# A change to a kernel

A Trainium2 kernel in Tile for eight cores. Each change is traced through the code before it is run; then its result is given, and at the end why.

## The reference

~~~python
import math
import jax, jax.numpy as jnp
from jax import lax
import numpy as np
D_MODEL = 2048
BATCH = 1
SEQ = 256
DEPTH = 1
MIX_WIDTH = D_MODEL
ATTN_WIDTH = MIX_WIDTH // 2
CONV_WIDTH = MIX_WIDTH - ATTN_WIDTH
HEAD_DIM = 128
N_HEADS = ATTN_WIDTH // HEAD_DIM
CONV_GROUP = 128
N_CONV_GROUPS = CONV_WIDTH // CONV_GROUP
CONV_K = 3
IN_WIDTH = 3 * ATTN_WIDTH + 3 * CONV_WIDTH
MOBA_BLOCK = 256
MOBA_TOPK = 3
Q_CHUNK = 32
D_FF = 5632
FFN_CONV_K = 3
EPS = 1e-6
NEG_INF = -1e30
kernel_name = "hybrid_moba_shortconv_convffn_block"
def rms_norm(x, g):
    x32 = x.astype(jnp.float32)
    y = x32 * lax.rsqrt(jnp.mean(x32 * x32, axis=-1, keepdims=True) + EPS)
    return (y * g.astype(jnp.float32)).astype(x.dtype)
def modulate(h, shift, scale):
    return h * (1.0 + scale[:, None, :]) + shift[:, None, :]
def causal_dwconv(x, w, b):
    K, C = w.shape
    y = lax.conv_general_dilated(
        x, w[:, None, :].astype(x.dtype), window_strides=(1,), padding=[(K - 1, 0)],
        dimension_numbers=("NWC", "WIO", "NWC"), feature_group_count=C)
    return y + b.astype(x.dtype)
def moba_attention(q, k, v):
    B, H, S, HD = q.shape
    s_pad = ((S + MOBA_BLOCK - 1) // MOBA_BLOCK) * MOBA_BLOCK
    pad = s_pad - S
    padw = ((0, 0), (0, 0), (0, pad), (0, 0))
    q = jnp.pad(q, padw)
    k = jnp.pad(k, padw)
    v = jnp.pad(v, padw)
    nb = s_pad // MOBA_BLOCK
    n_sel = min(MOBA_TOPK, nb)
    scale = 1.0 / math.sqrt(HD)
    kb = k.reshape(B, H, nb, MOBA_BLOCK, HD)
    vb = v.reshape(B, H, nb, MOBA_BLOCK, HD)
    kmean = jnp.mean(kb.astype(jnp.float32), axis=3)
    gate = jnp.einsum("bhsd,bhnd->bhsn", q.astype(jnp.float32), kmean)
    q_blk = jnp.arange(s_pad) // MOBA_BLOCK
    past = jnp.arange(nb)[None, :] < q_blk[:, None]
    gate = jnp.where(past[None, None], gate, NEG_INF)
    _, sel = lax.top_k(gate, n_sel)
    sel_valid = jnp.arange(n_sel)[None, :] < q_blk[:, None]
    base = (jnp.arange(B)[:, None] * H + jnp.arange(H)[None, :]) * nb
    flat_sel = sel + base[:, :, None, None]
    kb_flat = kb.reshape(B * H * nb, MOBA_BLOCK, HD)
    vb_flat = vb.reshape(B * H * nb, MOBA_BLOCK, HD)
    nq = s_pad // Q_CHUNK
    q_ch = q.reshape(B, H, nq, Q_CHUNK, HD).transpose(2, 0, 1, 3, 4)
    sel_ch = flat_sel.reshape(B, H, nq, Q_CHUNK, n_sel).transpose(2, 0, 1, 3, 4)
    valid_ch = sel_valid.reshape(nq, Q_CHUNK, n_sel)
    ids = jnp.arange(nq)
    def step(args):
        qc, selc, validc, ci = args
        blk = (ci * Q_CHUNK) // MOBA_BLOCK
        k_own = lax.dynamic_index_in_dim(kb, blk, axis=2, keepdims=False)
        v_own = lax.dynamic_index_in_dim(vb, blk, axis=2, keepdims=False)
        qpos = ci * Q_CHUNK + jnp.arange(Q_CHUNK)
        kpos = blk * MOBA_BLOCK + jnp.arange(MOBA_BLOCK)
        s_own = jnp.einsum("bhqd,bhkd->bhqk", qc, k_own).astype(jnp.float32) * scale
        s_own = jnp.where((kpos[None, :] <= qpos[:, None])[None, None], s_own, NEG_INF)
        k_sel = kb_flat[selc]
        v_sel = vb_flat[selc]
        s_sel = jnp.einsum("bhqd,bhqnkd->bhqnk", qc, k_sel).astype(jnp.float32) * scale
        s_sel = jnp.where(validc[None, None, :, :, None], s_sel, NEG_INF)
        s_all = jnp.concatenate(
            [s_own, s_sel.reshape(B, H, Q_CHUNK, n_sel * MOBA_BLOCK)], axis=-1)
        p = jax.nn.softmax(s_all, axis=-1)
        p_own = p[..., :MOBA_BLOCK].astype(v.dtype)
        p_sel = p[..., MOBA_BLOCK:].reshape(B, H, Q_CHUNK, n_sel, MOBA_BLOCK).astype(v.dtype)
        return (jnp.einsum("bhqk,bhkd->bhqd", p_own, v_own)
                + jnp.einsum("bhqnk,bhqnkd->bhqd", p_sel, v_sel))
    out = lax.map(step, (q_ch, sel_ch, valid_ch, ids))
    out = out.transpose(1, 2, 0, 3, 4).reshape(B, H, s_pad, HD)
    return out[:, :, :S]
def setup_float32(seed: int = 0) -> dict:
    key = jax.random.key(0)
    ks = jax.random.split(key, 20)
    f32 = jnp.float32
    nrm = lambda k, shape, s: jax.random.normal(k, shape, f32) * s
    gain = lambda k, shape: 1.0 + 0.02 * jax.random.normal(k, shape, f32)
    return {
        "x": jax.random.normal(ks[0], (BATCH, SEQ, D_MODEL), f32),
        "c": jax.random.normal(ks[1], (BATCH, D_MODEL), f32),
        "w_ada": nrm(ks[2], (DEPTH, D_MODEL, 6 * D_MODEL), 0.5 * D_MODEL ** -0.5),
        "b_ada": nrm(ks[3], (DEPTH, 6 * D_MODEL), 0.02),
        "norm1_g": gain(ks[4], (DEPTH, D_MODEL)),
        "w_in": nrm(ks[5], (DEPTH, D_MODEL, IN_WIDTH), D_MODEL ** -0.5),
        "q_norm_g": gain(ks[6], (DEPTH, HEAD_DIM)),
        "k_norm_g": gain(ks[7], (DEPTH, HEAD_DIM)),
        "conv_w": nrm(ks[8], (DEPTH, CONV_K, CONV_WIDTH), CONV_K ** -0.5),
        "conv_b": nrm(ks[9], (DEPTH, CONV_WIDTH), 0.02),
        "attn_out_g": gain(ks[10], (DEPTH, ATTN_WIDTH)),
        "conv_out_g": gain(ks[11], (DEPTH, CONV_WIDTH)),
        "w_out": nrm(ks[12], (DEPTH, MIX_WIDTH, D_MODEL), MIX_WIDTH ** -0.5),
        "norm2_g": gain(ks[13], (DEPTH, D_MODEL)),
        "w_ffn_up": nrm(ks[14], (DEPTH, D_MODEL, 2 * D_FF), D_MODEL ** -0.5),
        "ffn_conv_w": nrm(ks[15], (DEPTH, FFN_CONV_K, 2 * D_FF), FFN_CONV_K ** -0.5),
        "ffn_conv_b": nrm(ks[16], (DEPTH, 2 * D_FF), 0.02),
        "w_ffn_down": nrm(ks[17], (DEPTH, D_FF, D_MODEL), D_FF ** -0.5),
    }
def reference_float32(x, c, w_ada, b_ada, norm1_g, w_in, q_norm_g, k_norm_g, conv_w, conv_b,
              attn_out_g, conv_out_g, w_out, norm2_g, w_ffn_up, ffn_conv_w, ffn_conv_b,
              w_ffn_down):
    B, S, D = x.shape
    for l in range(DEPTH):
        mod = jax.nn.silu(c) @ w_ada[l] + b_ada[l]
        sh1, sc1, g1, sh2, sc2, g2 = jnp.split(mod, 6, axis=-1)
        h = modulate(rms_norm(x, norm1_g[l]), sh1, sc1)
        proj = h @ w_in[l]
        q, k, v, gb, gc, xt = jnp.split(
            proj, [ATTN_WIDTH, 2 * ATTN_WIDTH, 3 * ATTN_WIDTH,
                   3 * ATTN_WIDTH + CONV_WIDTH, 3 * ATTN_WIDTH + 2 * CONV_WIDTH], axis=-1)
        q = rms_norm(q.reshape(B, S, N_HEADS, HEAD_DIM), q_norm_g[l]).transpose(0, 2, 1, 3)
        k = rms_norm(k.reshape(B, S, N_HEADS, HEAD_DIM), k_norm_g[l]).transpose(0, 2, 1, 3)
        v = v.reshape(B, S, N_HEADS, HEAD_DIM).transpose(0, 2, 1, 3)
        attn = moba_attention(q, k, v).transpose(0, 2, 1, 3).reshape(B, S, ATTN_WIDTH)
        conv = gb * causal_dwconv(gc * xt, conv_w[l], conv_b[l])
        mixed = jnp.concatenate(
            [rms_norm(attn, attn_out_g[l]), rms_norm(conv, conv_out_g[l])], axis=-1)
        x = x + g1[:, None, :] * (mixed @ w_out[l])
        h2 = modulate(rms_norm(x, norm2_g[l]), sh2, sc2)
        u = causal_dwconv(h2 @ w_ffn_up[l], ffn_conv_w[l], ffn_conv_b[l])
        u_gate, u_up = jnp.split(u, 2, axis=-1)
        ffn = (jax.nn.silu(u_gate) * u_up) @ w_ffn_down[l]
        x = x + g2[:, None, :] * ffn
    return x
_drawn_inputs = setup_float32
def setup_float32(seed=0):
    import zlib
    import numpy as np
    out = dict(_drawn_inputs(seed))
    spreads = {}
    factors = {'norm1_g': 7.366,
     'q_norm_g': 8.0,
     'k_norm_g': 8.0,
     'conv_b': 8.0,
     'attn_out_g': 8.0,
     'conv_out_g': 8.0,
     'norm2_g': 8.0,
     'ffn_conv_b': 8.0}
    for name, (base, spread) in spreads.items():
        noise = np.random.default_rng([zlib.crc32(name.encode()), seed]).standard_normal(out[name].shape)
        drawn = base * np.exp(spread * noise) if base else spread * noise
        out[name] = __import__('jax').numpy.asarray(drawn.astype(out[name].dtype))
    for name, factor in factors.items():
        out[name] = (out[name] * factor).astype(out[name].dtype)
    return out
def setup_inputs():
    return {k: jnp.asarray(v).astype(jnp.bfloat16) for k, v in setup_float32(0).items()}
def reference(**inputs):
    out = reference_float32(**{k: v.astype(jnp.float32) for k, v in inputs.items()})
    return jax.tree.map(lambda v: v.astype(jnp.bfloat16), out)
~~~

## The kernel

This version passes the check below. Parts that the changes do not touch are left out, as marked.

~~~python
from contextlib import ExitStack
import numpy as np
import concourse.bass as bass
from concourse import mybir
from concourse.masks import make_identity
MESH = ("core_a", "core_b", "hbm")
QUAD = ("core_b", "hbm")
BF = mybir.dt.bfloat16
F32 = mybir.dt.float32
F16 = mybir.dt.float16
ALU = mybir.AluOpType
ACTF = mybir.ActivationFunctionType
AX = mybir.AxisListType
ENG = mybir.EngineType
EPS = 1e-6
NEG = -1e30
IN_FLIGHT_US = 2.9
LN_SET = "natural_log_exp_and_others"
SILU_SET = "silu_and_others"
def input_shard_spec():
    return {
        "norm1_g": (None, MESH),
        "norm2_g": (None, MESH),
        "w_in": (None, None, "core_a"),
        "conv_w": (None, None, QUAD),
        "conv_b": (None, QUAD),
        "attn_out_g": (None, QUAD),
        "conv_out_g": (None, QUAD),
        "w_out": (None, None, MESH),
        "w_ffn_down": (None, MESH, None),
    }
def kernel(tc, ins, outs):
# ... lines 33 to 37 left out
    with ExitStack() as es:
# ... lines 39 to 46 left out
        def ct(shape, dt, name):
            return const.tile(shape, dt, name=name)
        def ps(name, dt=F32):
            return psum.tile([128, 512 if dt == F32 else 1024], dt, name=name, tag="ps")
        mm = nc.tensor.matmul
        def ts(eng, o, i, s1, s2=0.0, op0=ALU.mult, op1=ALU.bypass):
            return eng.tensor_scalar(out=o, in0=i, scalar1=s1, scalar2=s2, op0=op0, op1=op1)
        def tt(eng, o, a, b, op):
            return eng.tensor_tensor(out=o, in0=a, in1=b, op=op)
        def stt(o, a, s, b, op0=ALU.mult, op1=ALU.mult):
            return nc.vector.scalar_tensor_tensor(out=o, in0=a, scalar=s, in1=b, op0=op0, op1=op1)
        modg = ct([128, 8, 4], F32, "modg")
        ag_mix = [ct([128, 8, 256], BF, f"ag_mix{j}") for j in range(2)]
        ag_rows = ct([8, 512], BF, "ag_rows")
        ag_x2 = [ct([128, 8, 258], BF, f"ag_x2_{j}") for j in range(2)]
        ag_rows2 = ct([8, 512], BF, "ag_rows2")
        PIECES = [(0, 0, 128), (0, 128, 128), (1, 0, 64), (1, 64, 64), (1, 128, 64), (1, 192, 32), (1, 224, 32)]
# ... lines 64 to 98 left out
        def after(d, dep, why):
            tc.add_manual_dep(
                d.ins, dep.ins.name,
                mybir.DependencyInfo(mybir.DependencyClass.Sync, mybir.DependencyReason.DATA), reason=why)
        def load(o, i, us, gate=None):
            d = nc.sync.dma_start(out=o, in_=i)
            if gate is not None:
# ... lines 106 to 112 left out
            if dep is not None and len(bulk) >= 6:
                after(d, dep, "bulk window")
            bulk.append((d, us))
        wad = ins["w_ada"][0].rearrange("(p kt) (m r c) -> p kt m r c", p=128, m=6, r=8)
        wada = {}
        def load_ada(m, pool=None, gate=None, hs=range(4)):
            if m in wada:
                w = wada[m]
            elif pool is None:
                w = adap.tile([128, 16, 256], BF, name=f"wada{m}", tag="wada")
                w = [w[:, 0:8, :], w[:, 8:16, :]]
            else:
                w = [pool.tile([128, 8, 256], BF, name=f"wada{m}_{i}", tag="xb")[:] for i in range(2)]
            for h in hs:
                load(w[h // 2][:, (h % 2) * 4:(h % 2) * 4 + 4, :],
                     wad[:, h * 4:h * 4 + 4, m, bass.ds(pid, 1), :].rearrange("p k o c -> p k (o c)"), 0.8,
                     gate if h == hs[0] else None)
            wada[m] = w
        x_sb = [xbp.tile([128, 2048], BF, name=f"x_sb{t}", tag="xb") for t in range(2)]
# ... lines 132 to 135 left out
        w_in = bigp.tile([128, 16, 3, 256], BF, name="w_in", tag="big")
        win = ins["w_in"][0].rearrange("(kt p) (m a c) -> p kt m a c", p=128, m=3, a=4)
        def load_win(m, h, gate=None):
            load(w_in[:, h * 4:h * 4 + 4, m, :],
                 win[:, h * 4:h * 4 + 4, m, bass.ds(pid % 4, 1), :].rearrange("p k o c -> p k (o c)"), 0.8, gate)
# ... lines 141 to 149 left out
        nc.vector.memset(onesr[:], 1.0)
        ones1 = ct([128, 1], BF, "ones1")
        nc.vector.memset(ones1[:], 1.0)
        ones8b = ct([8, 128], BF, "ones8b")
        nc.vector.memset(ones8b[:], 1.0 / 2048)
# ... lines 155 to 162 left out
        z = [ct([128, 258], BF, f"z{j}") for j in range(2)]
        x2s = [ct([128, 258], BF, f"x2s{j}") for j in range(2)]
        for j in range(2):
            nc.vector.memset(z[j][:, 0:2], 0.0)
            nc.vector.memset(x2s[j][:, 256:258], 0.0)
        nc.gpsimd.affine_select(out=mask[:], in_=mask[:], compare_op=ALU.is_ge, fill=NEG,
                                base=0, pattern=[[-1, 128]], channel_multiplier=1)
        nc.gpsimd.affine_select(out=selA[:], in_=selA[:], compare_op=ALU.is_ge, fill=0.0,
                                base=3, pattern=[[0, 128]], channel_multiplier=-1)
        nc.gpsimd.affine_select(out=selC[:], in_=selC[:], compare_op=ALU.is_ge, fill=0.0,
                                base=-4, pattern=[[0, 128]], channel_multiplier=1)
        def rsqrt(dst, src, tmp, scale=1.0):
            nc.scalar.activation(out=tmp, in_=src, func=ACTF.Ln, bias=eps_t[0:src.shape[0]], scale=scale)
            nc.scalar.activation(out=dst, in_=tmp, func=ACTF.Exp, scale=-0.5)
        small = psum1.tile([128, 512], F32, name="small")
        silu_c = ct([128, 16], F32, "silu_c")
        silu_e = ct([128, 16], F32, "silu_e")
        silu_p = ct([128, 16, 2], BF, "silu_p")
        ts(nc.vector, silu_e[:], c_sb[:], -1.0, 80.0, ALU.mult, ALU.min)
        nc.scalar.activation(out=silu_e[:], in_=silu_e[:], func=ACTF.Exp)
        ts(nc.vector, silu_e[:], silu_e[:], 1.0, 0.0, ALU.add, ALU.bypass)
        nc.vector.reciprocal(out=silu_e[:], in_=silu_e[:])
        tt(nc.vector, silu_c[:], c_sb[:], silu_e[:], ALU.mult)
        nc.vector.tensor_copy(out=silu_p[:, :, 0], in_=silu_c[:])
        tt(nc.vector, silu_p[:, :, 1], silu_c[:], silu_p[:, :, 0], ALU.subtract)
        def warm(n):
            w = ps("warm")
            for _ in range(n):
                mm(w[:], lhsT=onesd[:], rhs=warm_src[:], start=True, stop=True)
        warm(11)
        ss1 = ct([128, 2], F32, "ss1")
        rs1 = ct([128, 2], F32, "rs1")
        xs = [xbp.tile([128, 2048], F16, name=f"xs{t}", tag="xb") for t in range(2)]
# ... lines 196 to 204 left out
        p2 = par[:, 0:16].rearrange("p (j m) -> p j m", j=2)
        mods = ct([128, 12], F32, "mods")
        def ada_w(m, kt, j):
            return wada[m][kt // 8][:, kt % 8, j * 128:(j + 1) * 128]
        def gemv_red(m):
            nc.vector.tensor_reduce(out=mods[:, 2 * m:2 * m + 2],
                                    in_=small[:, 4 * m:4 * m + 4].rearrange("p (j h) -> p j h", h=2),
                                    op=ALU.add, axis=AX.X)
        def gemv(m, red=True):
            for j in range(2):
                col = m * 2 + j
                for kt in range(16):
                    mm(small[:, 2 * col:2 * col + 2], lhsT=ada_w(m, kt, j),
                       rhs=silu_p[:, kt, :], start=(kt == 0), stop=(kt == 15))
            if red:
                gemv_red(m)
        XB = [(0, 4), (4, 8), (8, 9), (9, 13), (13, 16)]
        xTb = [psum.tile([128, b - a, 256], F16, name=f"xT{a}", tag="ps") for a, b in XB]
        def xT(kt):
            for n, (a, b) in enumerate(XB):
                if a <= kt < b:
                    return xTb[n][:, kt - a, :]
        def xtrans(t):
            for kt in range(16):
                nc.tensor.transpose(xT(kt)[:, t * 128:(t + 1) * 128], xs[t][:, kt * 128:(kt + 1) * 128], ident16[:])
        msend = ct([128, 4], F32, "msend")
        mtmp = ct([128, 4], F32, "mtmp")
        xtrans(0)
        warm(2)
        gemv(1)
        tt(nc.vector, mtmp[:, 0:2], mods[:, 2:4], p2[:, :, 1], ALU.add)
        stt(msend[:, 0:2], mtmp[:, 0:2], 1.0, p2[:, :, 6], ALU.add, ALU.mult)
        gemv0b = ps("gemv0b")
        def gemv0(kts):
            for kt in kts:
                for j, o in ((0, small[:, 0:2]), (1, gemv0b[:, 0:2])):
                    mm(o, lhsT=ada_w(0, kt, j), rhs=silu_p[:, kt, :], start=(kt == 0), stop=(kt == 15))
        xtrans(1)
        nc.vector.tensor_copy(out=r3[:, 704:768], in_=r3[:, 640:704])
        for j in range(2):
            nc.tensor.transpose(tp[:, 64 + 8 * j:72 + 8 * j], r1[:, j * 128:(j + 1) * 128], ident[0:8, 0:8])
        for i in range(5):
            nc.tensor.transpose(tp[:, 80 + 8 * i:88 + 8 * i], r3[:, i * 128:(i + 1) * 128], ident[0:8, 0:8])
        nc.tensor.transpose(tp[:, 120:128], r3[:, 640:768], ident[0:8, 0:8])
        par2 = ct([128, 64], F32, "par2")
        nc.vector.tensor_copy(out=par2[:], in_=tp[:, 64:128])
        p1 = par2[:, 0:16].rearrange("p (j q) -> p j q", j=2)
        p3 = par2[:, 16:64].rearrange("p (i q) -> p i q", q=8)
        gemv0(range(12))
        warm(1)
        gemv0(range(12, 16))
        for j, o in ((0, small[:, 0:2]), (1, gemv0b[:, 0:2])):
            gate_mod = nc.vector.tensor_reduce(out=mods[:, j:j + 1], in_=o, op=ALU.add, axis=AX.X)
        tt(nc.vector, msend[:, 2:4], mods[:, 0:2], p2[:, :, 0], ALU.add)
        groups = [list(range(8))]
        shared = [modg, *ag_mix, ag_rows, *ag_x2, ag_rows2, *rrecv, *fin, xrecv, g2recv]
        cc = es.enter_context(tc.collective(replica_groups=groups, shared_outs=[t[:] for t in shared],
                                            sems=9 + 2 * len(PIECES)))
        sems = iter(cc.sems)
        def bcast(dst, src, pat="R p f -> S p R f"):
            s = next(sems)
            n = cc.remote_dma_broadcast_einops(dst, src, remote_sem=s, repeat=pat)
            cc.wait_inc(s, n, acquire=[dst])
        bcast(modg[:], msend[:])
        warm(4)
        load_win(0, 3, gate_mod)
        for m in (1, 2):
            for h in range(4):
                load_win(m, h)
        x_own = ct([128, 2, 256], BF, "x_own")
        for t in range(2):
            nc.gpsimd.tensor_copy(out=x_own[:, t, :], in_=x_sb[t][:, bass.ds(pid_g * 256, 256)])
        w_out = ct([128, 16, 256], BF, "w_out")
        wo = ins["w_out"][0].rearrange("(r j p) c -> p j r c", p=128, j=2)
        for j in range(2):
            for h in range(2):
                load(w_out[:, j * 8 + h * 4:j * 8 + h * 4 + 4, :], wo[:, j, h * 4:h * 4 + 4, :], 0.8)
        load_ada(2)
        load_ada(4)
        load_ada(3, xbp, hs=())
        def load_ada3_part(lo, hi, gate=None):
            load(wada[3][0][:, lo:hi, :], wad[:, lo:hi, 3, bass.ds(pid, 1), :].rearrange("p k o c -> p k (o c)"),
                 0.2 * (hi - lo), gate)
        load_ada3_part(0, 4)
        gains = ct([128, 2, 2], F32, "gains")
        for b in range(2):
            ts(nc.vector, gains[:, b, :], p1[:, :, 4 + b], roles[:, b:b + 1])
        gsel = ct([128, 2], F32, "gsel")
        tt(nc.vector, gsel[:], gains[:, 0, :], gains[:, 1, :], ALU.add)
        gq = ct([128, 1], F32, "gq")
        ts(nc.vector, gq[:], p1[:, 0, 6:7], roles[:, 0:1], roles[:, 1:2], ALU.mult, ALU.add)
        hT = ct([128, 16, 256], F16, "hT")
        HORDER = [0, 9, 1, 10, 2, 3, 11, 4, 12, 5, 6, 13, 7, 14, 8, 15]
        for kt in HORDER:
            r, j = kt // 2, kt % 2
            if kt < 9:
                ts(nc.vector, hT[:, kt, :], xT(kt), modg[:, r, j:j + 1], modg[:, r, 2 + j:3 + j], ALU.mult, ALU.add)
            else:
                nc.scalar.activation(out=hT[:, kt, :], in_=xT(kt), func=ACTF.Identity,
                                     scale=modg[:, r, j:j + 1], bias=modg[:, r, 2 + j:3 + j])
        att_cm = tc.sbuf_pool(name="att", bufs=1)
        att = att_cm.__enter__()
        def at(shape, dt, name):
            return att.tile(shape, dt, name=name)
        qb = [ps(f"q{j}") for j in range(2)]
        kb = [ps(f"k{j}") for j in range(2)]
        vb = [ps(f"v{j}") for j in range(2)]
        kss = ps("kss")
        def proj(o, m, j, kts):
            for n in kts:
                kt = HORDER[n]
                mm(o[:, 0:256], lhsT=w_in[:, kt, m, j * 128:(j + 1) * 128], rhs=hT[:, kt, :],
                   start=(n == 0), stop=(n == 15))
        qsq = [at([128, 256], BF, f"qsq{j}") for j in range(2)]
# ... lines 319 to 325 left out
        S = [None, None]
# ... lines 327 to 341 left out
        BLK = ((0, 128), (128, 384))
        vp, cvp, ob = {}, {}, {}
        def scores(j):
            S[j] = s = ps(f"S{j}")
            mm(s[:, 0:128], lhsT=qg[j][:, 0:128], rhs=kn[j][:, 0:128], start=True, stop=False)
            mm(s[:, 0:128], lhsT=ident[:], rhs=mask[:], start=False, stop=True)
            mm(s[:, 128:384], lhsT=qg[j][:, 128:256], rhs=kn[j][:, 0:256], start=True, stop=False)
            mm(s[:, 256:384], lhsT=ident[:], rhs=mask[:], start=False, stop=True)
        def kstat(j):
            mm(kss[:, j * 256:(j + 1) * 256], lhsT=onesd[:], rhs=ksq[j][:], start=True, stop=True)
        def knorm_act(j):
            rsqrt(krs[j][:], kss[:, j * 256:(j + 1) * 256], krs[j][:])
        def knorm_dve(j):
            stt(kn[j][:], kb[j][:, 0:256], p1[:, 0, 7:8], krs[j][:])
        def smax(j):
            for b, (lo, hi) in enumerate(BLK):
                nc.vector.reduce_max(out=mx[:, 2 * j + b:2 * j + b + 1], in_=S[j][:, lo:hi], axis=AX.X)
            stt(nmx[:, 2 * j:2 * j + 2], mx[:, 2 * j:2 * j + 2], -1.0, rsqs[:, 2 * j:2 * j + 2])
        def sexp(j):
            for b, (lo, hi) in enumerate(BLK):
                c = slice(2 * j + b, 2 * j + b + 1)
                nc.scalar.activation(out=p_sb[j][:, lo:hi], in_=S[j][:, lo:hi], func=ACTF.Exp, bias=nmx[:, c],
                                     scale=rsqs[:, c], accum_out=psumr[:, c])
        def pnorm(j):
            nc.vector.reciprocal(out=rinv[:, 2 * j:2 * j + 2], in_=psumr[:, 2 * j:2 * j + 2])
            for b, (lo, hi) in enumerate(BLK):
                c = slice(2 * j + b, 2 * j + b + 1)
                ts(nc.vector, pn[j][:, lo:hi], p_sb[j][:, lo:hi], rinv[:, c])
        def zmul(j):
            tt(nc.vector, z[j][:, 2:258], v16[j][:], kb[j][:, 0:256], ALU.mult)
        def vtrans(j):
            vp[j] = ps(f"vp{j}", BF)
            for b in range(2):
                nc.tensor.transpose(vp[j][:, b * 128:(b + 1) * 128], v16[j][:, b * 128:(b + 1) * 128], ident[:])
        def ptrans(j):
            for i in range(3):
                nc.tensor.transpose(vp[j][:, 512 + i * 128:640 + i * 128], pn[j][:, i * 128:(i + 1) * 128], ident[:])
        def conv3(j):
            cvp[j] = ps(f"cvp{j}")
            for k in range(3):
                mm(cvp[j][:, 0:256], lhsT=dconv[:, j, k, :], rhs=z[j][:, k:k + 256], start=(k == 0), stop=(k == 2))
        def attn_out(j):
            ob[j] = ps(f"o{j}")
            mm(ob[j][:, 0:256], lhsT=vT[j][:, 0:128], rhs=pT_sb[j][:, 0:256], start=True, stop=False)
            mm(ob[j][:, 128:256], lhsT=vT[j][:, 128:256], rhs=pT_sb[j][:, 256:384], start=False, stop=True)
        def conv_val(j):
            stt(cv[j][:], cvp[j][:, 0:256], p1[:, j, 3:4], qgC[j][:], ALU.add, ALU.mult)
        def branch(j):
            stt(val[j][:], ob[j][:, 0:256], roles[:, 0:1], cv[j][:], ALU.mult, ALU.add)
        def mix_out(j):
            ts(nc.vector, mix[j][:], val[j][:], gsel[:, j:j + 1])
            bcast(ag_mix[j][:], mix[j][:])
            nc.scalar.activation(out=msq[j][:], in_=val[j][:], func=ACTF.Square)
        for n in range(16):
            for j in range(2):
                proj(qb[j], 0, j, (n,))
        for j in range(2):
            nc.scalar.activation(out=qsq[j][:], in_=qb[j][:, 0:256], func=ACTF.Square)
# ... lines 400 to 402 left out
        for j in range(2):
            for k in range(3):
                ts(nc.vector, dconv[:, j, k, :], ident[:], p1[:, j, k:k + 1])
        proj(kb[0], 1, 0, range(16))
        for j in range(2):
            for b in range(2):
                mm(small[:, 64 + 2 * j + b:65 + 2 * j + b], lhsT=qsq[j][:, b * 128:(b + 1) * 128], rhs=ones1[:],
                   start=True, stop=True)
        nc.scalar.activation(out=ksq[0][:], in_=kb[0][:, 0:256], func=ACTF.Square)
        rsqrt(rsq[:], small[:, 64:68], rsq[:], 1.0 / 128)
        ts(nc.vector, rsqs[:], rsq[:], sm_scale)
        proj(kb[1], 1, 1, range(6))
        kstat(0)
        knorm_act(0)
        knorm_dve(0)
        proj(kb[1], 1, 1, range(6, 16))
        nc.scalar.activation(out=ksq[1][:], in_=kb[1][:, 0:256], func=ACTF.Square)
        proj(vb[0], 2, 0, range(6))
        kstat(1)
        scores(0)
        knorm_act(1)
        smax(0)
        knorm_dve(1)
        sexp(0)
        proj(vb[0], 2, 0, range(6, 16))
        nc.scalar.copy(out=v16[0][:], in_=vb[0][:, 0:256])
        proj(vb[1], 2, 1, range(6))
        scores(1)
        pnorm(0)
        smax(1)
        zmul(0)
        vtrans(0)
        proj(vb[1], 2, 1, range(6, 11))
        nc.scalar.copy(out=vT[0][:], in_=vp[0][:, 0:256])
        ptrans(0)
        proj(vb[1], 2, 1, range(11, 16))
        sexp(1)
        nc.vector.tensor_copy(out=pT_sb[0][:], in_=vp[0][:, 512:896])
        nc.scalar.copy(out=v16[1][:], in_=vb[1][:, 0:256])
        conv3(0)
        attn_out(0)
        pnorm(1)
        zmul(1)
        vtrans(1)
        ptrans(1)
        nc.scalar.copy(out=vT[1][:], in_=vp[1][:, 0:256])
        nc.scalar.copy(out=pT_sb[1][:], in_=vp[1][:, 512:896])
        conv3(1)
        conv_val(0)
        branch(0)
        mix_out(0)
        attn_out(1)
        conv_val(1)
        branch(1)
        mix_out(1)
        warm(3)
        gemv(2, red=False)
        rows = ps("rows")
        for j in range(2):
            mm(rows[0:1, 0:256], lhsT=ones1[:], rhs=msq[j][:], start=(j == 0), stop=(j == 1))
        rows_sb = ct([1, 512], BF, "rows_sb")
        gate_mix = nc.vector.tensor_copy(out=rows_sb[:, 0:256], in_=rows[0:1, 0:256])
        tt(nc.vector, rows_sb[:, 256:512], rows[0:1, 0:256], rows_sb[:, 0:256], ALU.subtract)
        bcast(ag_rows[:], rows_sb[:], pat="R p f -> S (R p) f")
        gemv(4, red=False)
        gemv_red(2)
        gemv_red(4)
        xo_ps = ps("xo_ps", BF)
        for j in range(2):
            for t in range(2):
                nc.tensor.transpose(xo_ps[:, j * 256 + t * 128:j * 256 + (t + 1) * 128],
                                    x_own[:, t, j * 128:(j + 1) * 128], ident[:])
        xo = ct([128, 2, 256], F32, "xo")
        nc.scalar.copy(out=xo[:], in_=xo_ps[:, 0:512].rearrange("p (j t) -> p j t", j=2))
        att_cm.__exit__(None, None, None)
        work = es.enter_context(tc.sbuf_pool(name="work", bufs=2, reuse_waits="tile"))
        load_ada(3, gate=gate_mix, hs=(1, 2, 3))
        wu = ins["w_ffn_up"][0].rearrange("(r j p) (h s c) -> p j r h s c", p=128, j=2, h=2, s=8)
        w_upA = ct([128, 16, 2, 384], BF, "w_upA")
        w_upB = ct([128, 16, 2, 320], BF, "w_upB")
        def load_up(w, c0, cw, n, gate=None, lo=0, hi=4):
            q, h = n // 2, n % 2
            load(w[:, q * 4 + lo:q * 4 + hi, h, :],
                 wu[:, q // 2, (q % 2) * 4 + lo:(q % 2) * 4 + hi, h, bass.ds(pid, 1), c0:c0 + cw]
                 .rearrange("p r o c -> p r (o c)"), cw * (hi - lo) / 1280.0, gate)
        load_up(w_upA, 0, 384, 0)
        load_up(w_upA, 0, 384, 1)
        mg = ct([128, 8], F32, "mg")
        tt(nc.vector, mg[:, 0:2], mods[:, 4:6], p2[:, :, 2], ALU.add)
        tt(nc.vector, mtmp[:, 2:4], mods[:, 8:10], p2[:, :, 4], ALU.add)
        stt(mg[:, 2:4], mtmp[:, 2:4], 1.0, p2[:, :, 7], ALU.add, ALU.mult)
        gA = ct([128, 2], F32, "gA")
        tt(nc.vector, gA[:], mg[:, 0:2], mg[:, 2:4], ALU.mult)
        xoA = ct([128, 2, 256], F32, "xoA")
        for c in range(2):
            nc.scalar.activation(out=xoA[:, c, :], in_=xo[:, c, :], func=ACTF.Identity, scale=mg[:, 2 + c:3 + c])
        acc = [[ps(f"acc{b}{c}") for c in range(2)] for b in range(2)]
        def outproj(j, c, bs=range(2)):
            for b in bs:
                for q in range(4):
                    r = b * 4 + q
                    mm(acc[b][c][:, 0:256], lhsT=w_out[:, j * 8 + r, c * 128:(c + 1) * 128],
                       rhs=ag_mix[j][:, r, :], start=(j == 0 and q == 0), stop=(j == 1 and q == 3))
        outproj(0, 0)
        tot = ps("tot")
        for b, sel in ((0, selA), (1, selC)):
            for i in range(2):
                mm(tot[:, b * 256:(b + 1) * 256], lhsT=sel[:], rhs=ag_rows[:, i * 256:(i + 1) * 256],
                   start=(i == 0), stop=(i == 1))
        rsm = ct([128, 512], F32, "rsm")
        rsqrt(rsm[:], tot[:], rsm[:])
        gemv3b = ps("gemv3b")
        def gemv3(kts):
            for kt in kts:
                for j, o in ((0, small[:, 12:14]), (1, gemv3b[:, 0:2])):
                    mm(o, lhsT=ada_w(3, kt, j), rhs=silu_p[:, kt, :], start=(kt == 0), stop=(kt == 15))
        outproj(1, 0)
        gemv3(range(8))
        outproj(0, 1, (0,))
        gemv3(range(8, 16))
        outproj(0, 1, (1,))
        x2 = ct([128, 2, 256], F32, "x2")
        x2sq = ct([128, 2, 256], BF, "x2sq")
        us = []
        for c in range(2):
            ta = work.tile([128, 256], F16, name="ta")
            tb = work.tile([128, 256], F16, name="tb")
            tt(nc.vector, ta[:], acc[0][c][:, 0:256], rsm[:, 0:256], ALU.mult)
            tt(nc.vector, tb[:], acc[1][c][:, 0:256], rsm[:, 256:512], ALU.mult)
            g = tt(nc.vector, ta[:], ta[:], tb[:], ALU.add)
            us.append(ta)
            if c == 0:
                for i, o in ((0, small[:, 12:14]), (1, gemv3b[:, 0:2])):
                    stt(x2s[i][:, 256:257], o[:, 0:1], o[:, 1:2], p2[:, i, 3:4], ALU.add, ALU.add)
                outproj(1, 1)
                warm(6)
            g = stt(x2s[c][:, 0:256], ta[:], gA[:, c:c + 1], xoA[:, c, :], ALU.mult, ALU.add)
            if c == 0:
                gate_x2 = g
            bcast(ag_x2[c][:], x2s[c][:])
        for c in range(2):
            stt(x2[:, c, :], us[c][:], mg[:, c:c + 1], xo[:, c, :], ALU.mult, ALU.add)
            nc.scalar.activation(out=x2sq[:, c, :], in_=x2[:, c, :], func=ACTF.Square)
        for n in range(2, 8):
            load_up(w_upA, 0, 384, n, gate_x2 if n == 2 else None)
        for n in range(8):
            load_up(w_upB, 384, 320, n)
        pmix = ct([128, 4], F32, "pmix")
        wsum = ct([128, 12], F32, "wsum")
        nc.gpsimd.memset(wsum[:], 0.0)
        for h in range(2):
            dst = wsum[:, h * 6:h * 6 + 5]
            tt(nc.gpsimd, dst, p3[:, 0:5, 3 * h], p3[:, 0:5, 3 * h + 1], ALU.add)
            tt(nc.gpsimd, dst, dst, p3[:, 0:5, 3 * h + 2], ALU.add)
            pr = slice(64 * h, 64 * h + 64)
            dst = wsum[pr, 5:6]
            tt(nc.gpsimd, dst, p3[pr, 5:6, 3 * h], p3[pr, 5:6, 3 * h + 1], ALU.add)
            tt(nc.gpsimd, dst, dst, p3[pr, 5:6, 3 * h + 2], ALU.add)
            nc.gpsimd.tensor_copy(out=pmix[pr, 3:4], in_=p3[pr, 5, 6 + h:7 + h])
            nc.gpsimd.tensor_copy(out=pmix[pr, 0:3], in_=p3[pr, 5, 3 * h:3 * h + 3])
        uA = [ps(f"uA{i}") for i in range(6)]
        def upA(n, tiles=range(6)):
            for s in n:
                for i in tiles:
                    mm(uA[i][:, 0:257], lhsT=w_upA[:, s, i % 2, (i // 2) * 128:(i // 2 + 1) * 128],
                       rhs=ag_x2[s // 8][:, s % 8, 0:257], start=(s == 0), stop=(s == 15))
        rt2 = ps("rt2")
        rows2_sb = ct([1, 512], BF, "rows2_sb")
        rs2 = ct([128, 256], F32, "rs2")
        upA(range(0, 2))
        for c in range(2):
            mm(rt2[0:1, 0:256], lhsT=ones1[:], rhs=x2sq[:, c, :], start=(c == 0), stop=(c == 1))
        nc.vector.tensor_copy(out=rows2_sb[:, 0:256], in_=rt2[0:1, 0:256])
        tt(nc.vector, rows2_sb[:, 256:512], rt2[0:1, 0:256], rows2_sb[:, 0:256], ALU.subtract)
        bcast(ag_rows2[:], rows2_sb[:], pat="R p f -> S (R p) f")
        x2hi = ct([128, 2, 256], BF, "x2hi")
        x2lo = ct([128, 2, 256], BF, "x2lo")
        nc.gpsimd.tensor_copy(out=x2hi[:], in_=x2[:])
        tt(nc.gpsimd, x2lo[:], x2[:], x2hi[:], ALU.subtract)
        upA(range(2, 8))
        for i in range(2):
            mm(rt2[:, 256:512], lhsT=ones8b[:], rhs=ag_rows2[:, i * 256:(i + 1) * 256], start=(i == 0), stop=(i == 1))
        rsqrt(rs2[:], rt2[:, 256:512], rs2[:])
        nc.scalar.preload_act_table_set(SILU_SET)
        upA(range(8, 12), range(3))
        for i in range(3):
            upA(range(12, 16), (i,))
        for i in range(3, 6):
            upA(range(8, 16), (i,))
        hid = [ct([128, 256], BF, f"hid{i}") for i in range(6)]
        nc.gpsimd.memset(hid[5][64:128, :], 0.0)
        def up_evac(u, key, ws, b):
            cst = work.tile([128, 1], F32, name="cst", bufs=6)
            stt(cst[:], u[:, 256:257], ws, b, ALU.mult, ALU.add)
            y = work.tile([128, 258], F32, name="y", tag=f"y{key % 6}", bufs=1)
            ts(nc.vector, y[:, 0:2], u[:, 256:257].to_broadcast([128, 2]), -1.0)
            tt(nc.vector, y[:, 2:258], u[:, 0:256], rs2[:], ALU.mult)
            return y, cst
        def conv_first(y, cst, w, h):
            u = work.tile([128, 256], F32, name="uo", tag=f"uo{h}", bufs=3)
            nc.scalar.activation(out=u[:], in_=y[:, 2:258], func=ACTF.Identity, scale=w[:, 2:3], bias=cst[:])
            return u
        def conv_taps(lst):
            for k in (1, 0):
                for y, u, w in lst:
                    stt(u[:], y[:, k:k + 256], w[:, k:k + 1], u[:], ALU.mult, ALU.add)
        def gate_act(ug, lo=0, hi=128):
            sg = work.tile([128, 256], F32, name="sg", bufs=3)
            nc.scalar.activation(out=sg[:] if hi == 128 else sg[64:128], in_=ug[lo:hi], func=ACTF.Silu)
            return sg
        yA, cA = {}, {}
        def evacA(i):
            h, q = i % 2, i // 2
            yA[i], cA[i] = up_evac(uA[i], i, wsum[:, h * 6 + q:h * 6 + q + 1], p3[:, q, 6 + h:7 + h])
        def taps(q, h):
            return p3[:, q, 3 * h:3 * h + 3]
        fA = {}
        def evac_pairA(q):
            evacA(2 * q)
            evacA(2 * q + 1)
            for h in range(2):
                fA[q, h] = conv_first(yA[2 * q + h], cA[2 * q + h], taps(q, h), h)
        def gateA(q):
            conv_taps([(yA[2 * q + h], fA[q, h], taps(q, h)) for h in range(2)])
            sg = gate_act(fA[q, 0])
            tt(nc.gpsimd, hid[q][:], sg[:], fA[q, 1][:], ALU.mult)
        evac_pairA(0)
        evac_pairA(1)
        uB = {}
        def upB(i, half):
            if i not in uB:
                uB[i] = ps(f"uB{i}")
            for s in range(half * 8, half * 8 + 8):
                lhs = (w_mix[:, s, :, :].rearrange("p h c -> p (h c)") if i == 4 else
                       w_upB[:, s, i % 2, (i // 2) * 128:(i // 2 + 1) * 128])
                mm(uB[i][:, 0:257], lhsT=lhs, rhs=ag_x2[s // 8][:, s % 8, 0:257], start=(s == 0), stop=(s == 15))
        w_mix = xbp.tile([128, 16, 2, 64], BF, name="w_mix", tag="xb")
        for half in range(2):
            sl = slice(half * 8, half * 8 + 8)
            nc.gpsimd.tensor_copy(out=w_mix[:, sl], in_=w_upB[:, sl, :, 256:320])
        for half in range(2):
            for i in range(2):
# ... lines 645 to 652 left out
        def evacB(i):
            if i < 4:
                h, q = i % 2, 3 + i // 2
                yB[i], cB[i] = up_evac(uB[i], i, wsum[:, h * 6 + q:h * 6 + q + 1], p3[:, q, 6 + h:7 + h])
            else:
                yB[i], cB[i] = up_evac(uB[i], i, wsum[:, 5:6], pmix[:, 3:4])
        w_dn = bigp.tile([128, 6, 2048], BF, name="w_dn", tag="big")
        wd = ins["w_ffn_down"][0]
        nc.gpsimd.memset(w_dn[64:128, 5, :], 0.0)
        for k in range(5):
            load(w_dn[:, k, :], wd[k * 128:(k + 1) * 128, :], 1.0)
# ... lines 664 to 667 left out
        def evac_firstB(i):
            evacB(i)
            fB[i] = conv_first(yB[i], cB[i], taps(3 + i // 2, i % 2) if i < 4 else pmix[:, 0:3], i % 2 if i < 4 else 2)
        evac_firstB(0)
        evac_firstB(1)
        conv_taps([(yB[i], fB[i], taps(3, i)) for i in range(2)])
        sg3 = gate_act(fB[0])
        evac_firstB(2)
        tt(nc.vector, hid[3][:], sg3[:], fB[1][:], ALU.mult)
        evac_firstB(3)
        conv_taps([(yB[2 + h], fB[2 + h], taps(4, h)) for h in range(2)])
        evac_firstB(4)
        sg4 = gate_act(fB[2])
        conv_taps([(yB[4], fB[4], pmix[:, 0:3])])
        tt(nc.vector, hid[4][:], sg4[:], fB[3][:], ALU.mult)
        sg5 = gate_act(fB[4], 0, 64)
        tt(nc.vector, hid[5][0:64], fB[4][64:128], sg5[64:128], ALU.mult)
        dn = {}
        def down(t, p, ks):
            if (t, p) not in dn:
                dn[t, p] = ps(f"dn{t}{p}")
            o = dn[t, p][:]
            if t == 0:
                o = o.rearrange("q (d c) -> q d c", d=8)
            for k in ks:
                w = w_dn[:, k, p * 512:(p + 1) * 512]
                if t == 0:
                    w = w_dn[:, k, :].rearrange("q (d c) -> q d c", d=8)[:, :, p * 64:(p + 1) * 64]
                mm(o, lhsT=hid[k][:, t * 128:(t + 1) * 128], rhs=w, start=(k == 0), stop=(k == 5))
        rs_tiles = [xbp.tile([128, 8, 256], BF, name=f"rsend{t}", tag="xb") for t in range(2)]
        rsend = [rs_tiles[t][:].rearrange("q d c -> q (d c)")[:, o * 8:(o + w) * 8].rearrange("q (d c) -> q d c", d=8)
                 for t, o, w in PIECES]
        def evac_down(t, p, piece, eng):
            _, o, w = PIECES[piece]
            dst = rsend[piece][:, :, p * 64 - o:p * 64 - o + 64]
            src = dn[t, p][:].rearrange("q (d c) -> q d c", d=8)
            if eng == 0:
                nc.vector.tensor_copy(out=dst, in_=src)
            else:
                nc.scalar.copy(out=dst, in_=src)
        def exchange(dst, src):
            s = next(sems)
            n = cc.remote_dma_broadcast_einops(dst, src, remote_sem=s, rearrange="R p S f -> S p R f")
            cc.wait_inc(s, n, acquire=[dst])
        def a2a(piece):
            exchange(rrecv[piece][:], rsend[piece])
# ... lines 714 to 726 left out
        def pick_even(dst, recv, n):
            v = recv[:].rearrange("p (b i) c -> p b i c", i=2)
            nc.scalar.activation(out=dst[:], in_=v[:, :, 0, :], func=ACTF.Identity, scale=roles[0:n, 0:1])
        def pick_odd(dst, recv, n):
            v = recv[:].rearrange("p (b i) c -> p b i c", i=2)
            stt(dst[:], v[:, :, 1, :], roles[0:n, 1:2], dst[:], ALU.mult, ALU.add)
        def fin_out(i):
            t, o, w = PIECES[i]
            if t == 0:
                return fin[0][:, :, o:o + w]
            b = o // 64
            f = fin[1][:].rearrange("p r c -> p (r c)")[:, b * 512:(b + 1) * 512]
            return f.rearrange("p (r c) -> p r c", r=8)[:, :, o % 64:o % 64 + w]
        def reduce_dve(i):
            tmp = work.tile([128, 128], F32, name="rtmp")
            nc.vector.tensor_reduce(out=tmp[:, 0:PIECES[i][2]], in_=rrecv[i][:].rearrange("p r w -> p w r"), op=ALU.add, axis=AX.X)
            return tmp[:, 0:PIECES[i][2]]
        def reduce_pe(i):
            w = PIECES[i][2]
            acc_ = ps(f"red{i}")
            for r in range(8):
                mm(acc_[:, 0:w], lhsT=ident[:], rhs=rrecv[i][:, r, :], start=(r == 0), stop=(r == 7))
            return acc_[:, 0:w]
        def finish(i, total):
            t, o, w = PIECES[i]
            g, x = (g2b, x2tok) if t == 0 else (g2rb, x2r[:].rearrange("p b c -> p (b c)"))
            tmp = work.tile([128, 128], F32, name="ftmp")
            tt(nc.vector, tmp[:, 0:w], total, g[:, o:o + w], ALU.mult)
            op = tt(nc.vector, fs[i][:], tmp[:, 0:w], x[:, o:o + w], ALU.add)
            bcast(fin_out(i), fs[i][:])
            return op
        def store(t, lo, hi, eng=nc.sync):
            return eng.dma_start(out=out[t * 128:(t + 1) * 128, lo:hi],
                                 in_=fin[t][:].rearrange("p r c -> p (r c)")[:, lo:hi])
        def store_rows(t, lo, hi, eng=nc.sync):
            return eng.dma_start(out=out[t * 128 + lo:t * 128 + hi, :],
                                 in_=fin[t][lo:hi].rearrange("p r c -> p (r c)"))
# ... lines 764 to 832 left out
~~~

## The check

Each version is built for the chip and then run in the instruction-level simulator with its race detector on. The run must end, and the outputs must be finite and agree with the reference within bounds. A version can fail by a data race, a semaphore race, a deadlock, NaN or inf, wrong values, a read of memory that it has not written, or a refusal by the build. The simulator fills memory that was never written with NaN and refuses most reads of bytes that still belong to an earlier tile. Tile gives a tile its slot at its first write; tiles of one tag take their slots in the order in which the code first writes them, while other ready work may be reordered; a deadlock over slots is found when the kernel is built.

## Change 1, to the kernel above

~~~diff
--- before.py
+++ after.py
@@ -238,7 +238,8 @@
         def gemv0(kts):
             for kt in kts:
                 for j, o in ((0, small[:, 0:2]), (1, gemv0b[:, 0:2])):
-                    mm(o, lhsT=ada_w(0, kt, j), rhs=silu_p[:, kt, :], start=(kt == 0), stop=(kt == 15))
+                    last = mm(o, lhsT=ada_w(0, kt, j), rhs=silu_p[:, kt, :], start=(kt == 0), stop=(kt == 15))
+            return last
         xtrans(1)
         nc.vector.tensor_copy(out=r3[:, 704:768], in_=r3[:, 640:704])
         for j in range(2):
@@ -252,14 +253,14 @@
         p3 = par2[:, 16:64].rearrange("p (i q) -> p i q", q=8)
         gemv0(range(12))
         warm(1)
-        gemv0(range(12, 16))
+        gate_mod = gemv0(range(12, 16))
         for j, o in ((0, small[:, 0:2]), (1, gemv0b[:, 0:2])):
-            gate_mod = nc.vector.tensor_reduce(out=mods[:, j:j + 1], in_=o, op=ALU.add, axis=AX.X)
+            nc.vector.tensor_reduce(out=mods[:, j:j + 1], in_=o, op=ALU.add, axis=AX.X)
         tt(nc.vector, msend[:, 2:4], mods[:, 0:2], p2[:, :, 0], ALU.add)
         groups = [list(range(8))]
         shared = [modg, *ag_mix, ag_rows, *ag_x2, ag_rows2, *rrecv, *fin, xrecv, g2recv]
         cc = es.enter_context(tc.collective(replica_groups=groups, shared_outs=[t[:] for t in shared],
-                                            sems=9 + 2 * len(PIECES)))
+                                            sems=10 + 2 * len(PIECES)))
         sems = iter(cc.sems)
         def bcast(dst, src, pat="R p f -> S p R f"):
             s = next(sems)
@@ -435,11 +436,13 @@
         proj(vb[1], 2, 1, range(6, 11))
         nc.scalar.copy(out=vT[0][:], in_=vp[0][:, 0:256])
         ptrans(0)
-        proj(vb[1], 2, 1, range(11, 16))
+        proj(vb[1], 2, 1, range(11, 14))
+        conv3(0)
+        proj(vb[1], 2, 1, range(14, 16))
         sexp(1)
         nc.vector.tensor_copy(out=pT_sb[0][:], in_=vp[0][:, 512:896])
         nc.scalar.copy(out=v16[1][:], in_=vb[1][:, 0:256])
-        conv3(0)
+        conv_val(0)
         attn_out(0)
         pnorm(1)
         zmul(1)
@@ -448,7 +451,6 @@
         nc.scalar.copy(out=vT[1][:], in_=vp[1][:, 0:256])
         nc.scalar.copy(out=pT_sb[1][:], in_=vp[1][:, 512:896])
         conv3(1)
-        conv_val(0)
         branch(0)
         mix_out(0)
         attn_out(1)
@@ -531,18 +533,26 @@
             tt(nc.vector, tb[:], acc[1][c][:, 0:256], rsm[:, 256:512], ALU.mult)
             g = tt(nc.vector, ta[:], ta[:], tb[:], ALU.add)
             us.append(ta)
+            tt(nc.vector, ta[:], ta[:], tb[:], ALU.add)
+            us.append(ta)
+            def x2_cols(lo, hi):
+                return stt(x2s[c][:, lo:hi], ta[:, lo:hi], gA[:, c:c + 1], xoA[:, c, lo:hi], ALU.mult, ALU.add)
             if c == 0:
+                x2_cols(0, 128)
+                bcast(ag_x2[0][:, :, 0:128], x2s[0][:, 0:128])
                 for i, o in ((0, small[:, 12:14]), (1, gemv3b[:, 0:2])):
                     stt(x2s[i][:, 256:257], o[:, 0:1], o[:, 1:2], p2[:, i, 3:4], ALU.add, ALU.add)
+                gate_x2 = x2_cols(128, 256)
+                bcast(ag_x2[0][:, :, 128:258], x2s[0][:, 128:258])
                 outproj(1, 1)
-                warm(6)
-            g = stt(x2s[c][:, 0:256], ta[:], gA[:, c:c + 1], xoA[:, c, :], ALU.mult, ALU.add)
-            if c == 0:
-                gate_x2 = g
-            bcast(ag_x2[c][:], x2s[c][:])
+                warm(4)
+            else:
+                x2_cols(0, 256)
+                bcast(ag_x2[1][:], x2s[1][:])
         for c in range(2):
             stt(x2[:, c, :], us[c][:], mg[:, c:c + 1], xo[:, c, :], ALU.mult, ALU.add)
             nc.scalar.activation(out=x2sq[:, c, :], in_=x2[:, c, :], func=ACTF.Square)
+        tt(nc.gpsimd, x2sq[:, 0, :], x2sq[:, 0, :], x2sq[:, 1, :], ALU.add)
         for n in range(2, 8):
             load_up(w_upA, 0, 384, n, gate_x2 if n == 2 else None)
         for n in range(8):
@@ -569,9 +579,13 @@
         rt2 = ps("rt2")
         rows2_sb = ct([1, 512], BF, "rows2_sb")
         rs2 = ct([128, 256], F32, "rs2")
-        upA(range(0, 2))
-        for c in range(2):
-            mm(rt2[0:1, 0:256], lhsT=ones1[:], rhs=x2sq[:, c, :], start=(c == 0), stop=(c == 1))
+        for lo, hi in ((0, 128), (128, 257)):
+            for n in range(2):
+                for i in range(6):
+                    mm(uA[i][:, lo:hi], lhsT=w_upA[:, n, i % 2, (i // 2) * 128:(i // 2 + 1) * 128],
+                       rhs=ag_x2[0][:, n, lo:hi], start=(n == 0 and lo == 0), stop=False)
+        upA(range(2, 4))
+        mm(rt2[0:1, 0:256], lhsT=ones1[:], rhs=x2sq[:, 0, :], start=True, stop=True)
         nc.vector.tensor_copy(out=rows2_sb[:, 0:256], in_=rt2[0:1, 0:256])
         tt(nc.vector, rows2_sb[:, 256:512], rt2[0:1, 0:256], rows2_sb[:, 0:256], ALU.subtract)
         bcast(ag_rows2[:], rows2_sb[:], pat="R p f -> S (R p) f")
@@ -579,15 +593,15 @@
         x2lo = ct([128, 2, 256], BF, "x2lo")
         nc.gpsimd.tensor_copy(out=x2hi[:], in_=x2[:])
         tt(nc.gpsimd, x2lo[:], x2[:], x2hi[:], ALU.subtract)
-        upA(range(2, 8))
+        upA(range(4, 8))
         for i in range(2):
             mm(rt2[:, 256:512], lhsT=ones8b[:], rhs=ag_rows2[:, i * 256:(i + 1) * 256], start=(i == 0), stop=(i == 1))
         rsqrt(rs2[:], rt2[:, 256:512], rs2[:])
         nc.scalar.preload_act_table_set(SILU_SET)
-        upA(range(8, 12), range(3))
-        for i in range(3):
+        upA(range(8, 12), range(4))
+        for i in range(4):
             upA(range(12, 16), (i,))
-        for i in range(3, 6):
+        for i in range(4, 6):
             upA(range(8, 16), (i,))
         hid = [ct([128, 256], BF, f"hid{i}") for i in range(6)]
         nc.gpsimd.memset(hid[5][64:128, :], 0.0)
~~~

### Trace

1. Hunks in order.
   - `gemv0` returns its last matmul, and `gate_mod` becomes that matmul instead of a `tensor_reduce`.
   - `sems=9 + ...` becomes `10 + ...`.
   - `conv3(0)` moves between `proj(vb[1], ..., range(11, 14))` and `range(14, 16)`. `conv_val(0)` moves ahead of `attn_out(0)`.
   - The `x2` loop gains a second `tt(... ta, ta, tb, add)` and a second `us.append(ta)`. It also gains a helper `x2_cols`, and splits the broadcast of `x2s[0]` into columns 0:128 and 128:258. `warm(6)` becomes `warm(4)`.
   - GpSimd adds `x2sq[:, 1]` into `x2sq[:, 0]`.
   - The first two `upA` trips are split by columns. The row-sum pair becomes one matmul. Later `upA` ranges become (2,4), (4,8), and `range(4)`/`range(4, 6)`.

2. Gate. `load_win(0, 3, gate_mod)` hands the object on to `load`, whose gate handling is partly left out. `gate_mod` is now the result of `mm`, for kt = 15, j = 1. `after` needs only `dep.ins`, an attribute of an instruction handle. The matmul precedes the load in the code and depends on nothing the load writes, since `w_in` is not its operand. No cycle follows. The reduces still write `mods[:, 0:2]` before `msend[:, 2:4]` reads them.

3. Semaphores. `bcast` takes one per call. Printed calls before: modg 1, mix 2, rows 1, x2 2, rows2 1. After: x2 has 3 calls, one more, and the constant grows by one. Each call draws its own semaphore through `next(sems)`, so no two increment streams share one. The count closes.

4. `conv3(0)` earlier. It reads `z[0]`, written by `zmul(0)` and the memset of columns 0:2, both earlier in the code, and `dconv`, written before `proj(kb[0], ...)`. Could its `ps` slot wait on something behind it on TensorE? First-write order around it is vb1, S1, vp0, cvp0, o0, both before and after, because `vb[1]` was first written by `range(6)`. Earlier tiles that could give up a slot include kss (last read by `knorm_act(1)`), kb0 (last read by `zmul(0)`), vb0 (last read by the `v16[0]` copy) and S0 (last read by `sexp(0)`). None of these readers depends on the final two `vb[1]` trips. The psum pool's buffer count is left out, but no printed dependency makes a cycle.

5. `conv_val(0)` earlier. It reads `cvp[0]`, already created by the moved `conv3(0)`, plus `p1` and `qgC[0]`. The writer of `qgC` lies in left-out lines. `branch(0)` still follows both `conv_val(0)` and `attn_out(0)`, so `cv[0]` and `ob[0]` are ready.

6. The `x2` loop, c = 0. The printed lines write `ta = acc[0][0]*rsm[:, 0:256]`, call it a, and `tb = acc[1][0]*rsm[:, 256:512]`, call it b. Then `g = tt(nc.vector, ta[:], ta[:], tb[:], ALU.add)` gives a + b. This context line remains. The added line `tt(nc.vector, ta[:], ta[:], tb[:], ALU.add)` runs again, in place: ta = a + 2b. Question: does anything reset `ta` or `tb` between the two? No line lies there except `us.append(ta)`. VectorE executes both, and Tile orders the dependent pair, so the second sum is certain.

7. Meaning of b. `acc[1]` gathers ranks r = 4..7 of `ag_mix`, and `rsm[:, 256:512]` comes from `selC`, which keeps rows 4 and above: the conv half of `mixed @ w_out`. Counting it twice changes the mixer output by the whole conv contribution. With `conv_out_g` scaled by 8, this is of the order of the residual branch itself, not rounding.

8. The list `us`. After c = 0 it holds [ta0, ta0]; after c = 1, [ta0, ta0, ta1, ta1]. The later loop reads `us[c]` for c = 0 and 1: ta0 and ta0. So `x2[:, 1, :]` takes the output-projection values of column block 0, scaled by `mg[:, 1:2]`, in place of block 1. The tiles stay live in the two-buffer `work` pool: ta0 and ta1 take two slots, so nothing is read stale. The values are finite and wrong.

9. Split broadcast. `x2_cols(0, 128)` writes `x2s[0][:, 0:128]`. The second send covers 128:258: `x2_cols(128, 256)` writes 128:256, the `stt` into `x2s[i][:, 256:257]` writes 256, and the early memset covers 257. Every sent byte is written first. `x2_cols` reads `c` and `ta` when called, inside the same trip, so the closure binds correctly. Each `wait_inc` acquires its own slice of `ag_x2[0]`.

10. Column-split `upA`. For each `uA[i]`, n = 0, lo = 0 has `start=True`; n = 1, lo = 0 accumulates. Then lo = 128, n = 0 has start False. The Trainium skill's PSUM page states that a first matmul clears the bits over the whole 2 KiB bank and that a later write overwrites where the bit is clear, so columns 128:257 are overwritten at n = 0 and added at n = 1. `upA(range(2, 4))` onward adds columns 0:257. The last trips: tiles 0..3 get s = 8..11 then 12..15; tiles 4 and 5 get 8..15. All six see 0..15 once, with stop at 15.

11. `x2sq` add. GpSimd reads and writes SBUF only, bf16, in place elementwise. Both halves are written by ScalarE beforehand. `rt2[0:1, 0:256]` is then one matmul with start and stop. Only rounding to bf16 is added; the later `start=True` on `rt2[:, 256:512]` clears bits, not data.

12. Weighing. The synchronization, slot and PSUM changes trace as ordered, with no certain build refusal seen. The doubled accumulate of `tb` and the duplicated `us` entries occur on every schedule and reach the output through `x2s` (FFN input) and `x2` (residual). No division or exponent makes them non-finite. The forecast is that the run ends with finite outputs far outside the bounds.

Verdict before the run: it gives wrong values (chance of passing: 2 in 100).

### Result

The version gave wrong values.

~~~text
AssertionError: relative error 5.032605e-01 > 2e-2
assert 0.5032604784938127 < 0.02
~~~

## Trying a fix

Steps 6 to 8 of the trace found this fault: the second `tt` into `ta` and the second `us.append(ta)`. The message's relative error of 0.503 against the bound 0.02 is finite and of order one, as a doubled conv half and a wrong column block for `x2[:, 1, :]` would give. A repair needs one sum and one append per trip.

~~~diff
--- before.py
+++ after.py
@@ -532,6 +532,4 @@
             tt(nc.vector, ta[:], acc[0][c][:, 0:256], rsm[:, 0:256], ALU.mult)
             tt(nc.vector, tb[:], acc[1][c][:, 0:256], rsm[:, 256:512], ALU.mult)
-            g = tt(nc.vector, ta[:], ta[:], tb[:], ALU.add)
-            us.append(ta)
             tt(nc.vector, ta[:], ta[:], tb[:], ALU.add)
             us.append(ta)
~~~

With one sum, `ta` is a + b again, and `us` holds one tile per column block, so both `x2s` and `x2` get the reference's values. The name `g` has no later reader in the printed loop. What remains is what the wrong values could have hidden: the extra bf16 rounding of the `x2sq` sum, which is small, the bank shared by column-split `upA` groups, and the two sends into parts of `ag_x2[0]`, whose semaphore count closes at one more. Chance of passing: 87 in 100.

The patched version passed the check.

The pass confirms that one sum and one append per trip suffice with every other hunk of the change left in, the GpSimd add into `x2sq[:, 0, :]` included. The patch cures the fault and gives up nothing of the change but the doubled lines. It adds no ordering, and the printed code shows no other place to mend. No hunk was tested alone, the share of each error was not measured, and the patched version was not run on a chip.

## Why change 1 failed

The rule is the arithmetic of the code. An in-place add that is written twice is executed twice, and a list read by position returns whatever was appended there. Tile orders the dependent pair; it does not ask whether the second add was meant. Before the change each trip held one add and one append, which kept `us[c]` equal to the tile of column block c. A chip would compute the same wrong sums, since the program itself asks for them.

The trace in hindsight. The forecast was right, and steps 6 to 8 decided it. The pass settles the doubts of steps 2, 3, 4, 5 and 9 for the simulator: the matmul gate, the semaphore count of `10 + 2 * len(PIECES)`, the moved `conv3(0)` and `conv_val(0)`, and the split broadcast all remain in the patched version. The column-split start flags of step 10 and the GpSimd add of step 11 remain too, so the extra bf16 rounding of that sum stays within the bounds. Steps 2, 3, 4 and 5 rested partly on left-out lines: the body of `load`, the later calls that draw from `sems`, the psum buffer count and the writer of `qgC`. The trace named no further fault, and the run shows none.

To carry over. When a hunk adds lines next to unchanged context, read the resulting loop body whole: an in-place accumulate or a list append that already stands there runs twice if the hunk writes it again, and later indexing by position can then pick the wrong entry.
